# Convolution and Fourier mixing, expert-choice mixture of experts, final RMS norm

A Trainium2 kernel in raw Bass, and a series of changes to it. Each change is traced through the code, then its result is given.

The kernel normalises ten 128-row tiles, projects them with split high and low operands on the tensor engine, mixes them by a short convolution and a Fourier transform, and adds the result to the residual. A router then picks rows for 16 experts, whose units run in a software pipeline: the scalar and vector engines split weights `SPL` units ahead of the tensor engine. Pool and the SP queue move data between DRAM and SBUF. During the last expert the accumulated rows are loaded into `fx`, squared on the scalar engine, scaled on the vector engine and stored, and the last expert's own rows are then written over them by indirect DMA. Every cross-engine order comes from explicit semaphores, such as `f_in`, `fo_ok`, `f_out`, `hTl_ok` and `u_done`.

## The inputs

The reference program's inputs, by name, type and shape:

~~~text
x_prompt: float32 [1, 1024, 1024]
x_sample: float32 [1, 256, 1024]
norm_mix: float32 [1, 1024]
w_in: float32 [1, 1024, 2048]
conv_w: float32 [1, 3, 512]
g_conv: float32 [1, 512]
g_fourier: float32 [1, 512]
w_out: float32 [1, 1024, 1024]
norm_ffn: float32 [1, 1024]
w_router: float32 [1, 1024, 16]
w_gate: float32 [1, 16, 1024, 2816]
w_up: float32 [1, 16, 1024, 2816]
w_down: float32 [1, 16, 2816, 1024]
norm_final: float32 [1024]
~~~

## The kernel

This version passes the check below. Parts that the changes do not touch are left out, as marked.

~~~python
from contextlib import ExitStack
import concourse.bass as bass
import numpy as np
from concourse import mybir
F32 = mybir.dt.float32
F32R = mybir.dt.float32r
U32 = mybir.dt.uint32
ALU = mybir.AluOpType
ACT = mybir.ActivationFunctionType
AX_X = mybir.AxisListType.X
P = 128
D = 1024
SEQ, DEC = 1024, 256
T = SEQ + DEC
TILES = T // P
DH = D // 2
GROUP = 64
KD = D // P
JH = DH // P
E = 16
F = 2816
FB = F // P
HID = 4 * P
NC = F // HID + 1
INS = 4 * NC - 2
CAP, CAPS = 2 * SEQ // E, 2 * DEC // E
C = CAP + CAPS
UNITS = INS + FB // 2
FW = 2 * P
KH = KD // 2
LASTS = [1 + 4 * c for c in range(NC)]
BATCH = ((0, 1), (2, 3), (4, 5))
NB = len(BATCH)
DOWNS = (INS + 6, UNITS - 1)
ENDS = [LASTS[b[-1]] for b in BATCH] + list(DOWNS)
TURNS = [min(n for n in range(len(ENDS)) if ENDS[n] > LASTS[c]) for c in range(NC)]
SAMPLE = NC + len(DOWNS)
UNIT = 2 * D
QS = P // CAPS
DQ = D // QS
RAW = 11
SPL = 3
EPS = 1e-6
HE = SEQ // 4 + 2
HO = SEQ // 4
SE = DEC // 4 + 2
SO = DEC // 4
LARGE = 2 * HE + 2 * HO
SMALL = 2 * SE + 2 * SO
HB = SEQ // 2 // P
AB_T = T
HALF = SEQ // 2
FX = 6
ROWS_STOP = {2: (0, 1, 2), 3: (3, 4, 5)}
ROWS_UNIT = {INS + 8: (6, 7), INS + 9: (8, 9)}
GROUPS = ((0, 4), (4, 8), (8, TILES))
HOME = tuple(t % FX for t in range(TILES))
EARLY = 3
PROJ = 4 * JH
PIECES = TILES // 2
def slot_of(i):
    return (i + RAW - EARLY) % RAW
def build(nc, x, norm_mix, w_in, conv_w, g_conv, g_fourier, w_out, norm_ffn, w_router, w_gate, w_up, w_down,
          norm_final, dft_d, dft_s, out):
    acc = nc.dram_tensor("acc_dram", (T, D), F32).ap()
    xn_d = nc.dram_tensor("xn_dram", (T, D), F32).ap()
    x_t = x.rearrange("(t p) d -> t p d", p=P)
# ... lines 68 to 78 left out
    with ExitStack() as ctx:
        base = 16512
        def at(name, offset, shape, dt=F32):
            return nc.alloc_sbuf_tensor_at(name, shape, dt, offset=base + offset)
        def sem(name):
            return ctx.enter_context(nc.semaphore(name))
        KB = 1024
# ... lines 86 to 100 left out
        VW = T + 4
# ... lines 102 to 146 left out
        GB = 2 * P
# ... lines 148 to 193 left out
        ps = ctx.enter_context(nc.psum_tensor("ps", [P, 8, 512], F32))
        psf = ps[:, :, :].rearrange("p b n -> p (b n)")
        def bank(b, n=1):
            return psf[:, b * 512:(b + n) * 512]
# ... lines 198 to 318 left out
        def blocks(c):
            return 4 if c else 2
# ... lines 321 to 336 left out
        def batch_blocks(b):
            first = first_block(BATCH[b][0])
            return first, sum(blocks(c) for c in BATCH[b])
        def three(eng, o, a_h, a_l, b_h, b_l, first, last):
            eng.matmul(o, a_h, b_h, start=first, stop=False, skip_group_check=True)
            eng.matmul(o, a_h, b_l, start=False, stop=False, skip_group_check=True)
            return eng.matmul(o, a_l, b_h, start=False, stop=last, skip_group_check=True)
        block = ctx.enter_context(nc.Block())
        @block.sync
        def _(sp):
            def load_win(n):
                if n < JH:
                    col = 3 * DH + n * P
                else:
                    j, q = divmod(n - JH, 3)
                    col = (1, 2, 0)[q] * DH + j * P
                sp.dma_start(win_raw[:, n % 2, :, :], win_v[:, :, col:col + P]).then_inc(win_in[n % 2], 16)
            for t in range(2):
                sp.dma_start(xt[:, t, :], x_t[t]).then_inc(raw_in[t], 16)
            sp.dma_start(gmix[:, :], norm_mix[0].rearrange("(k p) -> p k", p=P), allow_slow_non_contiguous=True).then_inc(gmix_in, 16)
            load_win(0)
            for t in range(2, 5):
                sp.dma_start(xt[:, t, :], x_t[t]).then_inc(raw_in[t], 16)
            load_win(1)
            for t in range(5, TILES):
                sp.dma_start(xt[:, t, :], x_t[t]).then_inc(raw_in[t], 16)
            sp.dma_start(gm2[:, 0:JH], g_conv[0].rearrange("(k p) -> p k", p=P), allow_slow_non_contiguous=True).then_inc(const_in, 16)
            sp.dma_start(gm2[:, JH:KD], g_fourier[0].rearrange("(k p) -> p k", p=P), allow_slow_non_contiguous=True).then_inc(const_in, 16)
            for i in range(3):
                sp.dma_start(cw[:, i, :], conv_w[0, i].rearrange("(k p) -> p k", p=P), allow_slow_non_contiguous=True).then_inc(const_in, 16)
            for n in range(2, PROJ):
                sp.wait_ge(winl_ok, n - 1)
                load_win(n)
                if n == 12:
                    sp.wait_ge(nrm_ps, 1)
                    for k in range(JH):
                        sp.dma_start(woc_raw[:, k, :], wout_v[k]).then_inc(woc_in, 16)
            sp.wait_ge(u_done, PROJ - 1)
            sp.wait_ge(winl_ok, PROJ)
            for k in range(JH):
                if k == 2:
                    sp.wait_ge(hT_half, 1)
                sp.dma_start(wof_raw[k][:, :], wout_v[JH + k]).then_inc(wof_in[k // 2], 16)
            def load_unit(e, i):
# ... lines 381 to 389 left out
                else:
# ... lines 391 to 393 left out
                    sp.dma_start(dst, src).then_inc(raw_in[slot_of(i)], 16)
            sp.wait_ge(u_done, PROJ + 1)
            sp.dma_start(gffn[:, :], norm_ffn.partition_broadcast(P)[:, 0, :]).then_inc(gffn_in, 16)
            sp.dma_start(wr[:, :, 0:E], w_router[0].rearrange("(k p) e -> p k e", p=P)).then_inc(gffn_in, 16)
            for s in range(2):
                sp.dma_start(xr[:, s, :], x_t[s]).then_inc(r_in[s], 16)
            sp.wait_ge(nrm_ps, 2)
            for i in range(EARLY):
                load_unit(0, i)
# ... lines 403 to 410 left out
            for s in range(2):
# ... lines 412 to 415 left out
                sp.dma_start(xn_t[t], xn[:, s, :]).then_inc(xn_out[s], 16)
            sp.wait_ge(of_done, TILES + 2)
            def released(i):
                if i < INS:
# ... lines 420 to 434 left out
            for s in range(FX):
                sp.wait_ge(f_out[s], 16 * HOME.count(s))
            sp.wait_ge(z_out, 32)
        @block.gpsimd
        def _(pool):
            for s, n in ((of_done, 2), (x1_ok, 1), (x2_ok, 1), (xn_ok, 2), (nT_ps, 2),
                         (acc_out[0], 16), (acc_out[1], 16), (xn_out[0], 16), (xn_out[1], 16),
                         (yS_ok, 1)):
                pool.sem_inc(s, n)
            pool.memset(ident[:, :], 0.0).then_inc(ident_ok, 1)
            pool.memset(ones[:, :], 1.0).then_inc(ident_ok, 1)
            pool.memset(eps[:, :], EPS).then_inc(ident_ok, 1)
# ... lines 447 to 463 left out
            for j in range(1, JH):
                pool.wait_ge(sqc_ok, j + 1)
                if j > 1:
                    pool.wait_ge(qs_ok, j - 1)
                pool.tensor_tensor(qc[:, :], qc[:, :], sqc[:, :], ALU.add).then_inc(qs_ok, 1)
            def stage_lo(t, s):
                pool.wait_ge(ysh_ok, t * 2 + 2)
# ... lines 471 to 474 left out
            def first_sum(t, s):
                pool.wait_ge(r_in[s], 16 * (t // 2 + 1))
                pool.wait_ge(oc_ok, t + 1)
                pool.tensor_tensor(xr[:, s, :], xr[:, s, :], x1t[:, :], ALU.add).then_inc(x1_ok, 1)
            pool.wait_ge(u_done, PROJ + 1)
            pool.memset(wr[:, :, E:CAPS], 0.0).then_inc(wr_ok, 1)
            pool.wait_ge(ysl_ok, 4)
# ... lines 482 to 527 left out
            def load_rows(t):
                pool.dma_start(fx[t][:, :], acc_t[t]).then_inc(f_in[t % FX], 16)
            def store_rows(t):
                pool.wait_ge(fo_ok, t + 1)
                pool.dma_start(out_t[t], fx[t][:, :]).then_inc(f_out[t % FX], 16)
            pool.wait_ge(added[0], (E - 1) * 16)
            pool.wait_ge(added[1], (E - 1) * 16)
# ... lines 535 to 537 left out
            pool.tensor_copy(cgate[:, 1:2], gateT[:, E + 31:E + 32]).then_inc(cg_ok, 1)
            pool.dma_start(gfin[:, :], norm_final.partition_broadcast(P)).then_inc(gfin_in, 16)
            for q in range(QS):
                pool.dma_start(gfinq[q * CAPS:(q + 1) * CAPS, :],
# ... lines 542 to 546 left out
            pool.wait_ge(p_ok, E * NC)
            pool.wait_ge(pe_unit, (E - 1) * UNITS + INS + 5)
            for t in range(3, FX):
                load_rows(t)
            for t in range(3):
                store_rows(t)
            pool.wait_ge(cg_ok, E * 4)
            pool.wait_ge(fs_ok, 3)
            pool.indirect_dma_start(accP[:, :], None, acc,
                                    bass.IndirectOffsetOnAxis(sidx[:, 0:1], 0)).then_inc(acc_in, 16)
            pool.indirect_dma_start(accS[:, :], None, acc_q,
                                    bass.IndirectOffsetOnAxis(sidx[:, 1:2], 0)).then_inc(acc_in, 16)
            for t in range(3, FX):
                store_rows(t)
            pool.wait_ge(pe_s, (E - 1) * SAMPLE + NC + 1)
            for t in range(FX, TILES):
                load_rows(t)
            for t in range(FX, TILES):
                store_rows(t)
            for s in range(FX):
                pool.wait_ge(f_out[s], 16 * HOME.count(s))
            pool.wait_ge(z_ok, 1)
            pool.indirect_dma_start(out, bass.IndirectOffsetOnAxis(sidx[:, 0:1], 0), accP[:, :], None).then_inc(z_out, 16)
            pool.wait_ge(z_ok, 2)
            pool.indirect_dma_start(out_q, bass.IndirectOffsetOnAxis(sidx[:, 1:2], 0), accS[:, :], None).then_inc(z_out, 16)
        @block.scalar
        def _(act):
            act.wait_ge(ident_ok, 3)
            act.activation(rt2[:, 0:1], eps[:, 0:1], ACT.Sqrt)
            def square_x(t):
# ... lines 577 to 583 left out
            def win_hi(n):
# ... lines 585 to 587 left out
                if n >= 2:
                    act.wait_ge(u_done, n - 1)
                for k in range(KD):
                    last = act.activation(win_h[:, n % 2, k, :], win_raw[:, n % 2, k, :], ACT.Copy, scale=gmix[:, k:k + 1])
                last.then_inc(winh_ok, 1)
            square_x(0)
            square_x(1)
            win_hi(0)
            for t in range(TILES):
# ... lines 597 to 605 left out
                act.activation(hT_h[:, :, t * P:(t + 1) * P],
                               bank((4, 6)[t % 2], 2).rearrange("p (k t) -> p k t", k=KD), ACT.Copy).then_inc(hTh_ok, 1)
            def halves(j):
                u = bank(3 * (j % 2), 3)
                act.wait_ge(u_done, j + 1)
                if j:
                    act.wait_ge(ab_ok, 4 * j)
# ... lines 613 to 631 left out
            def conv_copy(j):
                n = JH + 3 * j
                act.wait_ge(u_done, n + 1)
                if j == 0:
                    act.wait_ge(abl_ok, JH)
# ... lines 637 to 648 left out
            def conv_square(j):
                act.wait_ge(y_ok, j + 1 + (j == JH - 1))
                act.activation((sqc if j else qc)[:, :], yconv[:, j, :], ACT.Square).then_inc(sqc_ok, 1)
            def wo_hi(n):
                if n < JH:
# ... lines 654 to 660 left out
            for n in range(1, PROJ):
# ... lines 662 to 678 left out
                if n == 11:
                    act.wait_ge(nrm_ps, 1)
                    act.activation(rm[:, 1, :], bank(7)[:, 16:16 + TILES], ACT.Sqrt, bias=eps[:, 0:1], scale=1.0 / DH).then_inc(rn_rt, 1)
                if n == 14:
                    for k in range(JH):
                        wo_hi(k)
            def stage_hi(t, s):
                act.wait_ge(of_done, t + 1)
                for h, y in enumerate((yconv, yfour)):
                    if t == 0:
# ... lines 689 to 702 left out
            def part(t):
# ... lines 704 to 706 left out
                act.activation(x1t[:, :], bank(0, 2), ACT.Copy, scale=rn[:, 0, t:t + 1]).then_inc(oc_ok, 1)
            def rows(t, s):
                if t + 1 < TILES:
                    stage_hi(t + 1, 1 - s)
                ends = [n for n in range(3) if t == GROUPS[n][1]]
                if t < TILES and not ends:
                    part(t)
                if t >= 1:
                    act.wait_ge(nT_ps, t + 2)
                    if t > 4:
                        act.wait_ge(lg_ps, (t - 1) // 4)
                    act.activation(xnT[(t - 1) % 4][:, :, :], bank(4, 2).rearrange("p (k t) -> p k t", k=KD),
                                   ACT.Copy).then_inc(nT_ok, 1)
                if t < TILES and ends:
                    part(t)
                for n in ends:
                    group_logits(n)
                    group_exp(n)
                    group_rows(n)
                if t < TILES:
                    act.wait_ge(x2_ok, t + 2)
                    act.wait_ge(xn_out[s], 16 * (t // 2 + 1))
                    act.activation(xn[:, s, :], xr[:, s, :], ACT.Square, accum_out=ss[:, 2 + s:3 + s]).then_inc(ss_ok, 1)
                    act.wait_ge(ss_ok, t + 1)
                    act.activation(rt2[:, s:s + 1], ss[:, 2 + s:3 + s], ACT.Sqrt, bias=eps[:, 0:1], scale=1.0 / D).then_inc(rt_ok, 1)
# ... lines 732 to 736 left out
            wo_hi(JH + 3)
            act.wait_ge(nrm_ps, 2)
            act.activation(rm[:, 0, :], bank(7)[:, 0:TILES], ACT.Sqrt, bias=eps[:, 0:1], scale=1.0 / DH).then_inc(rn_rt, 1)
            for t in range(TILES + 1):
                rows(t, t % 2)
            def split_hi(e, i):
                act.wait_ge(raw_in[slot_of(i)], e * 80 + ((32, 64, 80)[i // RAW] + 16 * (slot_of(i) < TILES)))
                if isinstance(e, int) and e == 0 and i < SPL:
                    act.wait_ge(of_done, TILES + 2)
                else:
                    act.wait_ge(pe_unit, e * UNITS + (i - SPL + 1))
# ... lines 748 to 776 left out
            def row_squares(t):
                act.wait_ge(f_in[t % FX], 16 * (t // FX + 1))
                if t:
                    act.wait_ge(fs_ok, t)
# ... lines 781 to 788 left out
            def expert(e, last):
                for i in range(UNITS):
                    if i in LASTS:
                        silu_p(e, LASTS.index(i))
                    if i == UNITS - 1 and not last:
                        act.wait_ge(pe_unit, e * UNITS + UNITS)
                        act.wait_ge(cg_ok, e * 4 + 4)
                        act.activation(yP[:, :], bank(0, 2), ACT.Copy, scale=cgate[:, 0:1]).then_inc(yP_ok, 1)
                    n = i + SPL
                    if n < UNITS:
                        split_hi(e, n)
                    elif not last:
                        split_hi(e + 1, n - UNITS)
                    if i in ENDS:
                        b = ENDS.index(i)
                        for c in range(NC):
                            if TURNS[c] == b:
                                product_hi(e, c)
                        if 0 < b <= NB:
                            product_s(e, b - 1)
                        if last:
                            for t in ROWS_STOP.get(b, ()):
                                row_squares(t)
                            for t in ROWS_STOP.get(b, ()):
                                row_root(t)
                        if b < NB:
                            silu_s(e, b)
                        if b == NB and not last:
                            gathered_hi(e + 2)
                    if last:
                        for t in ROWS_UNIT.get(i, ()):
                            row_squares(t)
                            row_root(t)
                    if i == UNITS - 1 and not last:
                        act.wait_ge(pe_s, e * SAMPLE + SAMPLE)
                        act.activation(yS[:, :], bank(6)[:, 0:DQ], ACT.Copy, scale=cgate[:, 1:2]).then_inc(yS_ok, 1)
# ... lines 825 to 843 left out
        def _(dve):
            def scale_x(t):
                s = t % 2
                dve.wait_ge(x_rt, t + 1)
                dve.reciprocal(rr[:, s:s + 1], rm[:, 0, s:s + 1]).then_inc(x_r, 1)
                dve.wait_ge(x_r, t + 1)
                if t >= 2:
                    dve.wait_ge(xT_ps, t - 1)
                dve.tensor_scalar(xs[:, s, :], xt[:, t, :], rr[:, s:s + 1], None, ALU.mult).then_inc(xs_ok, 1)
            def win_lo(n):
                dve.wait_ge(winh_ok, n + 1)
                for k in range(KD):
                    last = dve.scalar_tensor_tensor(out=win_l[:, n % 2, k, :], in0=win_raw[:, n % 2, k, :],
                                                    scalar=gmix[:, k:k + 1], in1=win_h[:, n % 2, k, :].bitcast(F32),
                                                    op0=ALU.mult, op1=ALU.subtract)
                last.then_inc(winl_ok, 1)
            dve.wait_ge(gmix_in, 16)
            scale_x(0)
            scale_x(1)
            win_lo(0)
            for t in range(TILES):
                dve.wait_ge(hTh_ok, t + 1)
                hs = slice(t * P, (t + 1) * P)
                dve.tensor_tensor(hT_l[:, :, hs], bank((4, 6)[t % 2], 2).rearrange("p (k t) -> p k t", k=KD),
                                  hT_h[:, :, hs].bitcast(F32), ALU.subtract).then_inc(hTl_ok, 1)
                if t < 2:
                    scale_x(t + 2)
                if t == 3:
                    scale_x(4)
                    win_lo(1)
                if 3 <= t < TILES - 2:
                    scale_x(t + 2)
            def sums_of(j):
                u = bank(3 * (j % 2), 3)
                dve.wait_ge(tmp_ok, 2 * (j + 1))
                if j:
                    dve.wait_ge(abl_ok, j)
                H1, H2 = SEQ // 2, DEC // 2
                for o, u0, t0, w, op in ((0, 0, 0, H1, ALU.add), (H1, 0, 0, H1, ALU.subtract),
                                         (SEQ, SEQ, H1, H2, ALU.add), (SEQ + H2, SEQ, H1, H2, ALU.subtract)):
                    dve.tensor_tensor(sums[:, o:o + w], u[:, u0:u0 + w], tmp[:, t0:t0 + w], op).then_inc(ab_ok, 1)
            def sums_lo(j):
                dve.wait_ge(abh_ok, j + 1)
                dve.tensor_tensor(AB_l[j % 2][:, :], sums[:, :], AB_h[j % 2][:, :].bitcast(F32), ALU.subtract).then_inc(abl_ok, 1)
            def channels_lo(j):
                for p in range(PIECES):
                    dve.wait_ge(Yh_ok, PIECES * j + p + 1)
                    dve.tensor_tensor(Y_l[:, 2 * p:2 * p + 2, :], bank(6 + p % 2).rearrange("p (t c) -> p t c", t=2),
                                      Y_h[:, 2 * p:2 * p + 2, :].bitcast(F32), ALU.subtract).then_inc(Yl_ok, 1)
            def waves(j, i):
                yp = yfour[:, j, 0:SEQ]
                b = bank(6)
                up_, down_, o, w, r0, r1 = (
                    (yp[:, 0:SEQ // 2 + 1:2], yp[:, SEQ - 2:SEQ // 2:-2], 0, SEQ // 4 + 1, 1, SEQ // 4),
                    (yp[:, 1:SEQ // 2:2], yp[:, SEQ - 1:SEQ // 2:-2], HE, SEQ // 4, 0, SEQ // 4))[i]
                dve.wait_ge(qcp_ok, 4 * j + i + 1)
                dve.tensor_tensor(up_, b[:, 0:w], qcp[:, o:o + w], ALU.subtract).then_inc(yf_ok, 1)
                dve.tensor_tensor(down_, b[:, r0:r1], qcp[:, o + r0:o + r1], ALU.add).then_inc(yf_ok, 1)
            def short_waves(j):
# ... lines 903 to 906 left out
                H = DEC // 4
# ... lines 908 to 912 left out
            def gated(j):
# ... lines 914 to 919 left out
                else:
                    dve.wait_ge(ty_ok, 2 * j)
                dve.wait_ge(u_done, n + 1)
                dve.wait_ge(uc_ok, j + 1)
                dve.tensor_tensor(v[:, 1:SEQ + 1], u[:, 0:SEQ], uc[:, 0:SEQ], ALU.mult)
                dve.tensor_tensor(v[:, SEQ + 3:T + 3], u[:, SEQ:T], uc[:, SEQ:T], ALU.mult).then_inc(v_ok, 1)
            def taps(j):
# ... lines 927 to 929 left out
                for i in (1, 2):
                    dve.scalar_tensor_tensor(out=tc[:, :], in0=v[:, i:i + T + 2], scalar=cw[:, i, j:j + 1],
                                             in1=tc[:, :], op0=ALU.mult, op1=ALU.add).then_inc(ty_ok, 1)
                    dve.wait_ge(ty_ok, j * 2 + i)
            def conv_out(j, t0, t1):
                n = JH + 3 * j + 2
                u = bank(3 * (n % 2), 3)
                dve.wait_ge(u_done, n + 1 + (t0 > 0))
                if j == 0:
                    dve.wait_ge(ds_done, 3 * JH)
# ... lines 940 to 990 left out
            def group_share(n):
# ... lines 992 to 997 left out
                dve.tensor_tensor(aff[:, 2, a:b, :], aff[:, 1, a:b, :], mx[:, a:b].unsqueeze(2).broadcast_to([P, b - a, E]),
                                  ALU.mult).then_inc(sx_ok[n], 1)
            def top(h, first, count):
                A, v, idx = ((A0, v0, i0), (A1, v1, i1))[h]
                dve.wait_ge(A_ok[h], 1)
                for r in range(first, first + count):
                    n = E
                    if h == 1 and r >= (CAP - CAPS) // 8:
                        n = 48
                        dve.wait_ge(A_ok[2], 1)
                    rs = slice(8 * r, 8 * r + 8)
                    if r:
                        dve.wait_ge(top_ok[h], 3 * r)
                    dve.max(v[0:n, rs], A[0:n, :]).then_inc(top_ok[h], 1)
                    dve.wait_ge(top_ok[h], 3 * r + 1)
                    dve.max_index(idx[0:n, rs], v[0:n, rs], A[0:n, :]).then_inc(top_ok[h], 1)
                    if r < CAP // 8 - 1:
                        dve.wait_ge(top_ok[h], 3 * r + 2)
                        dve.match_replace(A[0:n, :], v[0:n, rs], A[0:n, :], -2.0).then_inc(top_ok[h], 1)
            def second_sum(t, s):
                dve.wait_ge(x1_ok, t + 2)
                dve.wait_ge(of_done, t + 3)
                dve.scalar_tensor_tensor(out=xr[:, s, :], in0=bank(2, 2), scalar=rn[:, 1, t:t + 1],
                                         in1=xr[:, s, :], op0=ALU.mult, op1=ALU.add).then_inc(x2_ok, 1)
# ... lines 1022 to 1030 left out
            def group_logits(n):
# ... lines 1032 to 1034 left out
                dve.wait_ge(lg_ok, n + 1)
            def rows(t, s, early, mid, between, late, after):
                if early:
                    top(*early)
                if mid:
                    top(*mid)
                for n in range(2):
                    if t == GROUPS[n][1]:
                        group_logits(n)
                        group_shift(n)
                        if between:
                            top(*between)
                        group_share(n)
                if late:
                    top(*late)
                second_sum(t, s)
                if after:
                    top(*after)
                normed(t, s)
# ... lines 1054 to 1065 left out
            normed(0, 0)
            dve.memset(A1[:, :], -1.0).then_inc(pad_rt, 1)
            dve.memset(v1[:, :], 0.0)
            dve.memset(i1[:, :], 0)
            dve.memset(vals[:, :], 0.0)
            dve.memset(idxf[:, :], 0.0)
            dve.memset(qidxf[:, :], 0.0)
            for q in range(QS):
                dve.memset(qoff[32:48, q * CAPS:(q + 1) * CAPS], float(QS * SEQ + q)).then_inc(pad_rt, 1)
            for t in range(1, 4):
                rows(t, t % 2, None, None, None, None, None)
            rows(4, 0, None, None, None, None, (0, 0, 1))
            rows(5, 1, (0, 1, 3), None, None, (0, 4, 1), (0, 5, 1))
            rows(6, 0, (0, 6, 2), None, None, (0, 8, 1), (0, 9, 1))
            rows(7, 1, (0, 10, 3), None, None, (0, 13, 1), (0, 14, 1))
            top(0, 15, 1)
            dve.wait_ge(top_ok[0], CAP // 8 * 3 - 1)
            dve.tensor_scalar(i0f[:, :], i0[:, :], -float(HALF), None, ALU.add).then_inc(cast_ok, 1)
            rows(8, 0, None, None, None, None, (1, 0, 1))
            rows(9, 1, (1, 1, 3), None, None, (1, 4, 1), (1, 5, 1))
            top(1, 6, 3)
            group_logits(2)
            group_shift(2)
            top(1, 9, 1)
            group_share(2)
            top(1, 10, 6)
            dve.wait_ge(top_ok[1], CAP // 8 * 3 - 1)
            dve.wait_ge(pad_rt, 1 + QS)
            back = slice(CAP - 1, None, -1)
            dve.tensor_copy(i1f[:, :], i1[:, :]).then_inc(cast_ok, 1)
            dve.tensor_tensor(keep[:, :], v0[:, :], v1[0:E, back], ALU.is_ge).then_inc(pick_ok, 1)
# ... lines 1097 to 1136 left out
                                      ALU.mult).then_inc(pS_ok, 1)
            def product_lo(e, c):
                dve.wait_ge(gh_ok, e * NC + (c + 1))
                f, w = first_block(c), blocks(c)
                gb = g[:, f * GB:(f + w) * GB].rearrange("p (b n) -> p b n", b=w)
                dve.tensor_tensor(gb[:, :, 0:P], turned(c), gb.bitcast(F32)[:, :, P:2 * P], ALU.subtract).then_inc(gl_ok, 1)
            def row_scale(t):
                if t == 0:
                    dve.wait_ge(gfin_in, 16 * (1 + QS))
                dve.wait_ge(frt_ok, t + 1)
                dve.reciprocal(frr[:, t:t + 1], fss[:, TILES + t:TILES + t + 1]).then_inc(fr_ok, 1)
                dve.wait_ge(fr_ok, t + 1)
                dve.scalar_tensor_tensor(out=fx[t][:, :], in0=fx[t][:, :], scalar=frr[:, t:t + 1], in1=gfin[:, :],
                                         op0=ALU.mult, op1=ALU.mult).then_inc(fo_ok, 1)
            def adder():
                dve.tensor_tensor(same[:, 0:CAPS], ident[:, 0:CAPS], ident[:, CAPS:2 * CAPS], ALU.add).then_inc(same_ok, 1)
                for q in range(2, QS):
                    dve.wait_ge(same_ok, q - 1)
                    dve.tensor_tensor(same[:, 0:CAPS], same[:, 0:CAPS], ident[:, q * CAPS:(q + 1) * CAPS], ALU.add).then_inc(same_ok, 1)
                dve.wait_ge(same_ok, QS - 1)
                for q in range(1, QS):
                    dve.tensor_copy(same[:, q * CAPS:(q + 1) * CAPS], same[:, 0:CAPS]).then_inc(same_ok, 1)
            def expert(e, last):
                for i in range(UNITS):
                    if i in LASTS:
                        product(e, LASTS.index(i))
                    n = i + SPL
                    if n < UNITS:
                        split_lo(e, n)
                    elif not last:
                        split_lo(e + 1, n - UNITS)
                    if i in ENDS:
                        b = ENDS.index(i)
                        for c in range(NC):
                            if TURNS[c] == b:
                                product_lo(e, c)
                        if last:
                            for t in ROWS_STOP.get(b, ()):
                                row_scale(t)
                        if b < NB:
                            product_s(e, b)
                        if b == NB and not last:
                            gathered_lo(e + 2)
                    if last:
                        if i == 0:
                            adder()
                        for t in ROWS_UNIT.get(i, ()):
                            row_scale(t)
# ... lines 1185 to 1212 left out
        def _(pe):
            def turn_x(t):
                pe.wait_ge(xs_ok, t + 1)
                if t >= 2:
                    pe.wait_ge(hTl_ok, t - 1)
                for k in range(KD):
                    last = pe.transpose(bank((4, 6)[t % 2], 2)[:, k * P:(k + 1) * P], xs[:, t % 2, k * P:(k + 1) * P], ident[:, :])
                last.then_inc(xT_ps, 1)
            def project(n, t0, t1, between=None):
                u = bank(3 * (n % 2), 3)
                for k in range(KD):
                    for i, (w, h) in enumerate(((win_h, hT_h), (win_h, hT_l), (win_l, hT_h))):
                        for a in range(t0, t1, 512):
                            b = min(a + 512, t1)
                            last = pe.matmul(u[:, a:b], w[:, n % 2, k, :], h[:, k, a:b],
                                             start=(k == 0 and i == 0), stop=(k == KD - 1 and i == 2), skip_group_check=True)
                    if n == PROJ - 1 and t1 == T and k == JH - 1:
                        last.then_inc(hT_half, 1)
                    if k == KD - 1 and (t1 == T or n == PROJ - 1):
                        last.then_inc(u_done, 1)
                    if between is not None:
                        between(k)
            def project_ahead(n, t0, t1, tiles, turns):
                u = bank(3 * n, 3)
                pe.wait_ge(hTh_ok, tiles)
                for i, (w, h) in enumerate(((win_h, hT_h), (win_l, hT_h), (win_h, hT_l))):
                    if i == 0:
                        pe.wait_ge(winh_ok, n + 1)
                    elif i == 1:
                        pe.wait_ge(winl_ok, n + 1)
                    else:
                        pe.wait_ge(hTl_ok, tiles)
                    for k in range(KD):
                        last = pe.matmul(u[:, t0:t1], w[:, n, k, :], h[:, k, t0:t1], start=(k == 0 and i == 0),
                                         stop=(k == KD - 1 and i == 2), skip_group_check=True)
                        if (i, k) in turns:
                            turn_x(turns[i, k])
                if t1 == T:
                    last.then_inc(u_done, 1)
            def channels(j, p):
                if p == 0:
                    pe.wait_ge(abl_ok, j + 1)
                    if j:
                        pe.wait_ge(yf_ok, 8 * j)
                    else:
                        pe.wait_ge(dd_in, 16)
                if p >= 2:
                    pe.wait_ge(Yl_ok, PIECES * j + p - 1)
                for i in range(2):
                    ts = slice((2 * p + i) * P, (2 * p + i + 1) * P)
                    last = three(pe, bank(6 + p % 2)[:, i * 2 * P:(i + 1) * 2 * P], AB_h[j % 2][:, ts], AB_l[j % 2][:, ts],
                                 dd[:, 0, :], dd[:, 1, :], True, True)
                last.then_inc(dd_done, 1)
            def waves(j, i):
                if i == 0:
                    pe.wait_ge(Yl_ok, PIECES * (j + 1))
                    if j == 0:
                        pe.wait_ge(tab_in, 48)
                else:
                    pe.wait_ge(yf_ok, 8 * j + 2 * i)
                if i < 2:
                    for trig in range(2):
                        w = (HE, HO)[i]
                        o = i * 2 * HE + trig * w
                        cs = slice(trig * P, (trig + 1) * P)
                        for b in range(HB):
                            y = i * HB + b
                            last = three(pe, bank(6 + trig)[:, 0:w], Y_h[:, y, cs], Y_l[:, y, cs],
                                         tab_h[:, b, o:o + w], tab_l[:, b, o:o + w], b == 0, b == HB - 1)
                else:
                    for n in range(2):
                        for trig in range(2):
                            w = (SE, SO)[n]
                            o = n * 2 * SE + trig * w
                            cs = slice(trig * P, (trig + 1) * P)
                            y = 2 * HB + n
                            last = three(pe, bank(6)[:, o:o + w], Y_h[:, y, cs], Y_l[:, y, cs],
                                         tsm[:, 0, o:o + w], tsm[:, 1, o:o + w], True, True)
                last.then_inc(ds_done, 1)
            def norm_sums(q, col):
                for t in range(TILES):
                    last = pe.matmul(bank(7)[:, col + t:col + t + 1], q[:, t * P:(t + 1) * P], ones[:, 0:1],
                                     start=True, stop=True)
                last.then_inc(nrm_ps, 1)
            pe.wait_ge(ident_ok, 4)
            for t in range(2):
                turn_x(t)
            project_ahead(0, 0, 256, 2, {(0, 7): 2, (1, 7): 3})
            project_ahead(0, 256, 512, 4, {})
            project_ahead(1, 0, 512, 4, {(0, 4): 4, (1, 3): 5, (2, 2): 6, (2, 7): 7})
            project_ahead(0, 512, 1024, 8, {(0, 1): 8, (1, 0): 9})
            project_ahead(0, 1024, T, TILES, {})
            project(1, 512, 1024)
            project(1, 1024, T)
            def posts(n):
                def after(k):
                    if 3 <= n < 3 + JH and k < 3:
                        waves(n - 3, k)
                    if 2 <= n < 2 + JH and k >= 3:
                        channels(n - 2, k - 3)
                    if n == 10 and k == 3:
                        pe.wait_ge(qf_ok, 1)
                        norm_sums(qf, 16)
                return after
            for n in range(2, PROJ):
                pe.wait_ge(winl_ok, n + 1)
                if n - 2 < JH:
                    pe.wait_ge(ab_ok, 4 * (n - 1))
                else:
                    j, q = divmod(n - 2 - JH, 3)
# ... lines 1323 to 1325 left out
                else:
                    project(n, 0, 512)
                    project(n, 512, T)
            def half(t, s, h, done, between=()):
                wh, wl = ((woc_h, woc_l), (wof_h, wof_l))[h]
                for k in range(JH):
                    if k in between:
                        between[k]()
                    for n in range(2):
                        cs = slice(n * 512, (n + 1) * 512)
                        last = three(pe, bank(2 * h + n), ysh[s][:, JH * h + k, :], ysl[s][:, JH * h + k, :],
                                     wh[:, k, cs], wl[:, k, cs], k == 0, k == JH - 1)
                last.then_inc(done, 1)
            def rows_turned(t):
                pe.wait_ge(xn_ok, t + 3)
                if t:
                    pe.wait_ge(nT_ok, t)
                for k in range(KD):
                    last = pe.transpose(bank(4, 2)[:, k * P:(k + 1) * P], xn[:, t % 2, k * P:(k + 1) * P], ident[:, :])
                last.then_inc(nT_ps, 1)
            def router(n):
                a, b = GROUPS[n]
                pe.wait_ge(wr_ok, 1)
                pe.wait_ge(nT_ok, b)
                if n:
                    pe.wait_ge(lg_ok, n)
                for k in range(KD):
                    for t in range(a, b):
                        q = t - a
                        last = pe.matmul(bank(6)[q * CAPS:(q + 1) * CAPS, 0:P], wr[:, k, :], xnT[t % 4][:, k, :],
                                         start=k == 0, stop=k == KD - 1, skip_group_check=True)
                last.then_inc(lg_ps, 1)
            def logits_turned(n):
                pe.wait_ge(lgT_ok, n + 1)
                pe.transpose(bank(6)[:, P:2 * P], lgT[:, :], ident[:, :]).then_inc(lt_ps, 1)
            def rows(t, s):
                pe.wait_ge(ysl_ok, t * 2 + 1)
                if t:
                    pe.wait_ge(oc_ok, t)
                half(t, s, 0, oc_done)
                if t == 0:
                    pe.wait_ge(qs_ok, JH - 1)
                    pe.wait_ge(rn_rt, 1)
                    norm_sums(qc, 0)
                    pe.wait_ge(wol_ok, KD)
                else:
                    rows_turned(t - 1)
                pe.wait_ge(ysl_ok, t * 2 + 2)
                pe.wait_ge(x2_ok, t + 1)
                ends = [n for n in range(2) if t == GROUPS[n][1]]
                half(t, s, 1, of_done, {1: lambda: router(ends[0]), 2: lambda: logits_turned(ends[0])} if ends else {})
                for n in ends:
                    group_turned(n)
            def idle_turns(count):
                for _ in range(count):
                    pe.transpose(bank(0)[:, 0:P], ident[:, :], ident[:, :])
            def group_turned(n):
                a, b = GROUPS[n]
                pe.wait_ge(sx_ok[n], 5)
                pe.wait_ge(rn_rt, 2)
                if n:
                    pe.wait_ge(A_ok[n - 1], 1)
                for t in range(a, b):
                    last = pe.transpose(bank(7)[0:E, (t - a) * P:(t - a + 1) * P], aff[:, 2, t, :], ident[:, :])
                last.then_inc(aT_ps[n], 1)
            pe.wait_ge(wol_ok, JH)
            pe.wait_ge(y_ok, JH)
            rows(0, 0)
            pe.wait_ge(y_ok, JH + 1)
            pe.wait_ge(gffn_in, 32)
# ... lines 1396 to 1405 left out
            pe.transpose(bank(3)[:, 48:96], idxf[:, :], ident[0:48, 0:48])
            pe.transpose(bank(3)[:, 96:144], qidxf[:, :], ident[0:48, 0:48]).then_inc(lists_ps, 1)
            def gathered(n):
                pe.wait_ge(xg_in[0], n * 16)
                for k in range(KD):
                    last = pe.transpose(bank(4, 2)[:, k * P:(k + 1) * P], xg[:, k * P:(k + 1) * P], ident[:, :])
                last.then_inc(xg_ps, 1)
                pe.wait_ge(xg_in[1], n * 16)
                for h in range(2):
                    last = pe.transpose(bank(2)[:, h * P:(h + 1) * P], xgs[:, h * P:(h + 1) * P], ident[:, :])
                last.then_inc(xgs_ps, 1)
# ... lines 1417 to 1477 left out
            def expert(e, last_expert):
                later = not (isinstance(e, int) and e == 0)
                for i in range(UNITS):
                    pe.wait_ge(sl_ok, e * UNITS + (i + 1))
                    if i == 0:
                        pe.wait_ge(xTl_ok, e + 1)
                        if later:
                            pe.wait_ge(gs_ok, e * NB)
                    if i == first_unit(2) and later:
                        pe.wait_ge(yP_ok, e)
                    if i < INS:
                        prompt_in(e, i)
                    else:
                        f = 2 * (i - INS) + 1
                        pe.wait_ge(gl_ok, e * NC + (min(c for c in range(NC) if first_block(c) + blocks(c) > f) + 1))
                        prompt_down(e, i)
                    if i not in ENDS:
                        continue
                    b = ENDS.index(i)
                    for c in range(NC):
                        if TURNS[c] == b:
                            turn(e, c)
                    if b == 1 and later:
                        pe.wait_ge(yS_ok, e + 1)
                    if 0 < b <= NB:
                        turn_s(e, b - 1)
                    if b == NB and not last_expert:
                        gathered(e + 2)
                    if b == 0:
                        pe.wait_ge(xTs_ok, e + 1)
                    if b < NB:
                        for n, c in enumerate(BATCH[b]):
                            sample_in(e, c, n)
                    else:
                        first = INS if b == NB else ENDS[b - 1] + 1
                        f = 2 * (i - INS) + 1
                        pe.wait_ge(gs_ok, e * NB + (min(n for n in range(NB) if sum(batch_blocks(n)) > f) + 1))
                        sample_down(e, first, i)
            idle_turns(40)
            gathered(1)
            idle_turns(10)
            expert(0, False)
            with nc.Fori(1, E - 1, engines=(pe.engine,), hint_back_edge=True) as e:
                expert(e, False)
            expert(E - 1, True)
            pe.wait_ge(same_ok, 2 * QS - 2)
            pe.wait_ge(z_sq, 2)
            pe.matmul(bank(7)[:, 0:1], same[:, :], zss[:, 1:2], start=True, stop=True).then_inc(z_ps, 1)
def split12(a):
    a = a.astype(np.float32)
    bits = a.view(np.uint32).astype(np.uint64)
    hi = (((bits + 0x800) >> 12) << 12).astype(np.uint32).view(np.float32)
    return hi, a - hi
def tables():
    k = np.arange(GROUP)
# ... lines 1533 to 1547 left out
_INS = ["norm_mix", "w_in", "conv_w", "g_conv", "g_fourier", "w_out", "norm_ffn", "w_router", "w_gate", "w_up",
        "w_down", "norm_final"]
def kernel(**inputs):
# ... lines 1551 to 1559 left out
    for name, a in named.items():
        arrays[f"in_{name}_dram"] = a
        args[name] = nc.dram_tensor(f"in_{name}_dram", a.shape, mybir.dt.from_np(a.dtype), kind="ExternalInput").ap()
    args["out"] = nc.dram_tensor("out_0_dram", (T, D), F32, kind="ExternalOutput").ap()
# ... lines 1564 to 1568 left out
~~~

## The check

Each version is built for the chip and then run in the instruction-level simulator with its race detector on. The run must end, and the outputs must be finite and agree with the reference within bounds. A version can fail by a data race (a PSUM bank conflict among them), a semaphore race, a deadlock, NaN or inf, wrong values, a read of memory that it has not written, or a refusal by the build. The simulator fills memory that was never written with NaN and refuses most reads of bytes that still belong to an earlier tile.

## Change 1, to the kernel above

~~~diff
--- before.py
+++ after.py
@@ -51,8 +51,8 @@
 AB_T = T
 HALF = SEQ // 2
 FX = 6
-ROWS_STOP = {2: (0, 1, 2), 3: (3, 4, 5)}
-ROWS_UNIT = {INS + 8: (6, 7), INS + 9: (8, 9)}
+ROWS_STOP = {2: (0, 1, 2)}
+ROWS_UNIT = {INS + 7: (3, 4, 5), INS + 8: (6, 7), INS + 9: (8, 9)}
 GROUPS = ((0, 4), (4, 8), (8, TILES))
 HOME = tuple(t % FX for t in range(TILES))
 EARLY = 3
@@ -556,12 +556,10 @@
                                     bass.IndirectOffsetOnAxis(sidx[:, 0:1], 0)).then_inc(acc_in, 16)
             pool.indirect_dma_start(accS[:, :], None, acc_q,
                                     bass.IndirectOffsetOnAxis(sidx[:, 1:2], 0)).then_inc(acc_in, 16)
-            for t in range(3, FX):
-                store_rows(t)
             pool.wait_ge(pe_s, (E - 1) * SAMPLE + NC + 1)
             for t in range(FX, TILES):
                 load_rows(t)
-            for t in range(FX, TILES):
+            for t in range(3, TILES):
                 store_rows(t)
             for s in range(FX):
                 pool.wait_ge(f_out[s], 16 * HOME.count(s))
@@ -1075,10 +1073,10 @@
             for t in range(1, 4):
                 rows(t, t % 2, None, None, None, None, None)
             rows(4, 0, None, None, None, None, (0, 0, 1))
-            rows(5, 1, (0, 1, 3), None, None, (0, 4, 1), (0, 5, 1))
-            rows(6, 0, (0, 6, 2), None, None, (0, 8, 1), (0, 9, 1))
-            rows(7, 1, (0, 10, 3), None, None, (0, 13, 1), (0, 14, 1))
-            top(0, 15, 1)
+            rows(5, 1, (0, 1, 3), None, None, None, (0, 4, 1))
+            rows(6, 0, (0, 5, 3), None, None, None, (0, 8, 1))
+            rows(7, 1, (0, 9, 3), None, None, None, (0, 12, 1))
+            top(0, 13, 3)
             dve.wait_ge(top_ok[0], CAP // 8 * 3 - 1)
             dve.tensor_scalar(i0f[:, :], i0[:, :], -float(HALF), None, ALU.add).then_inc(cast_ok, 1)
             rows(8, 0, None, None, None, None, (1, 0, 1))
@@ -1289,14 +1287,20 @@
                             last = three(pe, bank(6)[:, o:o + w], Y_h[:, y, cs], Y_l[:, y, cs],
                                          tsm[:, 0, o:o + w], tsm[:, 1, o:o + w], True, True)
                 last.then_inc(ds_done, 1)
-            def norm_sums(q, col):
-                for t in range(TILES):
+            def norm_sums(q, col, a=0, b=TILES):
+                for t in range(a, b):
                     last = pe.matmul(bank(7)[:, col + t:col + t + 1], q[:, t * P:(t + 1) * P], ones[:, 0:1],
                                      start=True, stop=True)
-                last.then_inc(nrm_ps, 1)
+                if b == TILES:
+                    last.then_inc(nrm_ps, 1)
+            def idle_turns(count):
+                for _ in range(count):
+                    pe.transpose(bank(0)[:, 0:P], ident[:, :], ident[:, :])
             pe.wait_ge(ident_ok, 4)
+            idle_turns(20)
             for t in range(2):
                 turn_x(t)
+            idle_turns(6)
             project_ahead(0, 0, 256, 2, {(0, 7): 2, (1, 7): 3})
             project_ahead(0, 256, 512, 4, {})
             project_ahead(1, 0, 512, 4, {(0, 4): 4, (1, 3): 5, (2, 2): 6, (2, 7): 7})
@@ -1306,8 +1310,9 @@
             project(1, 1024, T)
             def posts(n):
                 def after(k):
-                    if 3 <= n < 3 + JH and k < 3:
-                        waves(n - 3, k)
+                    at = (0, 2, 4) if n == 2 + JH else (0, 1, 2)
+                    if 3 <= n < 3 + JH and k in at:
+                        waves(n - 3, at.index(k))
                     if 2 <= n < 2 + JH and k >= 3:
                         channels(n - 2, k - 3)
                     if n == 10 and k == 3:
@@ -1363,22 +1368,23 @@
                 if t:
                     pe.wait_ge(oc_ok, t)
                 half(t, s, 0, oc_done)
+                ends = [n for n in range(2) if t == GROUPS[n][1]]
                 if t == 0:
                     pe.wait_ge(qs_ok, JH - 1)
                     pe.wait_ge(rn_rt, 1)
-                    norm_sums(qc, 0)
                     pe.wait_ge(wol_ok, KD)
+                    between = {0: lambda: norm_sums(qc, 0, 0, 2), 1: lambda: norm_sums(qc, 0, 2, 6),
+                               2: lambda: norm_sums(qc, 0, 6, TILES)}
+                elif ends:
+                    rows_turned(t - 1)
+                    between = {1: lambda: router(ends[0]), 2: lambda: logits_turned(ends[0])}
                 else:
-                    rows_turned(t - 1)
+                    between = {3: lambda: rows_turned(t - 1)}
                 pe.wait_ge(ysl_ok, t * 2 + 2)
                 pe.wait_ge(x2_ok, t + 1)
-                ends = [n for n in range(2) if t == GROUPS[n][1]]
-                half(t, s, 1, of_done, {1: lambda: router(ends[0]), 2: lambda: logits_turned(ends[0])} if ends else {})
+                half(t, s, 1, of_done, between)
                 for n in ends:
                     group_turned(n)
-            def idle_turns(count):
-                for _ in range(count):
-                    pe.transpose(bank(0)[:, 0:P], ident[:, :], ident[:, :])
             def group_turned(n):
                 a, b = GROUPS[n]
                 pe.wait_ge(sx_ok[n], 5)
~~~

The change moves final rows 3 to 5 and their stores later, regroups the `top` rounds, spreads `waves`, `norm_sums` and `rows_turned` between matmul steps, and adds early `idle_turns`. Two things are to be checked: whether `fx[6]` to `fx[9]` are free when `load_rows` fills them without a preceding `fo_ok` wait for rows 3 to 5, and whether every wait inside `rows_turned` can be met from within `half`.

`load_rows(t)` fills `fx[t]` and adds 16 to `f_in[t % FX]`. With `FX = 6`, tiles 3 and 9 have separate entries of `fx` but share `f_in[3]`. The scalar engine's `row_squares(3)` waits for `f_in[3]` >= 16 and now stands at unit `INS + 7` = 29. Before `load_rows(9)`, Pool waits for `fo_ok` >= 3, `fs_ok` >= 3 and `pe_s` at `NC + 1`, the first down stop, unit 28. Unit 28 needs splits made in iteration 25. The `fo_ok` >= 4 wait of `store_rows(3)` now comes after the load.

`rows_turned(t - 1)` waits for `xn_ok` >= t + 2 and `nT_ok` >= t - 1. The first needs row t - 1, whose `second_sum` waits for `of_done` >= t + 2, that is, for second halves 0 to t - 1. The second needs copies of transposes issued in earlier rows. Those waits can be met.

The first place breaks: the raise of `f_in[3]` from 16 to 32 is not ordered after the wait for 16. The Trainium skill's DMA page says that two transfers in flight on one semaphore can satisfy a wait before the first has landed, so row 3 can be read stale.

Verdict: it fails with a semaphore race.

Result: the version failed with a semaphore race.

~~~text
SemaphoreRace: Activation (I-2037) waits for semaphore $232 f_in3 >= 16, which can be met by Pool (I-853) (incremented it to 16) and also by Pool (I-874) (incremented it to 32): on hardware the wait may pass after either.
~~~

## Change 2, to the kernel above

~~~diff
--- before.py
+++ after.py
@@ -51,8 +51,8 @@
 AB_T = T
 HALF = SEQ // 2
 FX = 6
-ROWS_STOP = {2: (0, 1, 2), 3: (3, 4, 5)}
-ROWS_UNIT = {INS + 8: (6, 7), INS + 9: (8, 9)}
+ROWS_STOP = {2: (0, 1, 2)}
+ROWS_UNIT = {INS + 7: (3, 4, 5), INS + 8: (6, 7), INS + 9: (8, 9)}
 GROUPS = ((0, 4), (4, 8), (8, TILES))
 HOME = tuple(t % FX for t in range(TILES))
 EARLY = 3
@@ -556,8 +556,6 @@
                                     bass.IndirectOffsetOnAxis(sidx[:, 0:1], 0)).then_inc(acc_in, 16)
             pool.indirect_dma_start(accS[:, :], None, acc_q,
                                     bass.IndirectOffsetOnAxis(sidx[:, 1:2], 0)).then_inc(acc_in, 16)
-            for t in range(3, FX):
-                store_rows(t)
             pool.wait_ge(pe_s, (E - 1) * SAMPLE + NC + 1)
             for t in range(FX, TILES):
                 load_rows(t)
@@ -1075,10 +1073,10 @@
             for t in range(1, 4):
                 rows(t, t % 2, None, None, None, None, None)
             rows(4, 0, None, None, None, None, (0, 0, 1))
-            rows(5, 1, (0, 1, 3), None, None, (0, 4, 1), (0, 5, 1))
-            rows(6, 0, (0, 6, 2), None, None, (0, 8, 1), (0, 9, 1))
-            rows(7, 1, (0, 10, 3), None, None, (0, 13, 1), (0, 14, 1))
-            top(0, 15, 1)
+            rows(5, 1, (0, 1, 3), None, None, None, (0, 4, 1))
+            rows(6, 0, (0, 5, 3), None, None, None, (0, 8, 1))
+            rows(7, 1, (0, 9, 3), None, None, None, (0, 12, 1))
+            top(0, 13, 3)
             dve.wait_ge(top_ok[0], CAP // 8 * 3 - 1)
             dve.tensor_scalar(i0f[:, :], i0[:, :], -float(HALF), None, ALU.add).then_inc(cast_ok, 1)
             rows(8, 0, None, None, None, None, (1, 0, 1))
@@ -1306,8 +1304,9 @@
             project(1, 1024, T)
             def posts(n):
                 def after(k):
-                    if 3 <= n < 3 + JH and k < 3:
-                        waves(n - 3, k)
+                    at = (0, 2, 4) if n == 2 + JH else (0, 1, 2)
+                    if 3 <= n < 3 + JH and k in at:
+                        waves(n - 3, at.index(k))
                     if 2 <= n < 2 + JH and k >= 3:
                         channels(n - 2, k - 3)
                     if n == 10 and k == 3:
@@ -1363,6 +1362,7 @@
                 if t:
                     pe.wait_ge(oc_ok, t)
                 half(t, s, 0, oc_done)
+                ends = [n for n in range(2) if t == GROUPS[n][1]]
                 if t == 0:
                     pe.wait_ge(qs_ok, JH - 1)
                     pe.wait_ge(rn_rt, 1)
~~~

The change scales final rows 3 to 5 at a later unit, removes one loop of `store_rows` calls, regroups the `top` rounds, respaces `waves` in one projection, and computes `ends` earlier. Two things are to be checked: whether the `store_rows` calls bring every `f_out[s]` to `16 * HOME.count(s)`, and whether the `top` calls for half 0 run each round once and in order.

`HOME` is (0, 1, 2, 3, 4, 5, 0, 1, 2, 3), so the closing waits ask 32 of `f_out[0]` to `f_out[3]` and 16 of `f_out[4]` and `f_out[5]`. The calls left are `store_rows` for 0 to 2 and 6 to 9. `f_out[3]` ends at 16, and `f_out[4]` and `f_out[5]` at 0, so those waits on Pool and SP cannot be met.

Half 0 has `CAP // 8` = 16 rounds. The calls take 0, then 1 to 3 and 4, 5 to 7 and 8, 9 to 11 and 12, and 13 to 15: each once, in order, with `top_ok[0]` at 47.

An earlier fault is met first. `load_rows(3)` and `load_rows(9)` both raise `f_in[3]`. The removed `store_rows(3)` waited for `fo_ok` >= 4, hence for row 3 to be scaled. Now Pool reaches `load_rows(9)` after `fo_ok` >= 3, `fs_ok` >= 3 and the `pe_s` stop of unit 28, while `row_squares(3)` waits for `f_in[3]` >= 16 at unit 29. Either load can meet that wait: a semaphore race, ahead of the `f_out` waits.

Verdict: it fails with a semaphore race.

Result: the version failed with a semaphore race.

~~~text
SemaphoreRace: Activation (I-2031) waits for semaphore $232 f_in3 >= 16, which can be met by Pool (I-853) (incremented it to 16) and also by Pool (I-874) (incremented it to 32): on hardware the wait may pass after either.
~~~

## Change 3, to the kernel above

~~~diff
--- before.py
+++ after.py
@@ -866,8 +866,9 @@
                 hs = slice(t * P, (t + 1) * P)
                 dve.tensor_tensor(hT_l[:, :, hs], bank((4, 6)[t % 2], 2).rearrange("p (k t) -> p k t", k=KD),
                                   hT_h[:, :, hs].bitcast(F32), ALU.subtract).then_inc(hTl_ok, 1)
-                if t < 2:
-                    scale_x(t + 2)
+                if t == 1:
+                    scale_x(2)
+                    scale_x(3)
                 if t == 3:
                     scale_x(4)
                     win_lo(1)
@@ -1146,7 +1147,7 @@
                 dve.wait_ge(frt_ok, t + 1)
                 dve.reciprocal(frr[:, t:t + 1], fss[:, TILES + t:TILES + t + 1]).then_inc(fr_ok, 1)
                 dve.wait_ge(fr_ok, t + 1)
-                dve.scalar_tensor_tensor(out=fx[t][:, :], in0=fx[t][:, :], scalar=frr[:, t:t + 1], in1=gfin[:, :],
+                dve.scalar_tensor_tensor(out=fx[t % FX][:, :], in0=fx[t % FX][:, :], scalar=frr[:, t:t + 1], in1=gfin[:, :],
                                          op0=ALU.mult, op1=ALU.mult).then_inc(fo_ok, 1)
             def adder():
                 dve.tensor_tensor(same[:, 0:CAPS], ident[:, 0:CAPS], ident[:, CAPS:2 * CAPS], ALU.add).then_inc(same_ok, 1)
~~~

The change issues `scale_x(2)` and `scale_x(3)` together after the second tile's `hT_l` subtraction, and makes `row_scale` index `fx` by `t % FX`. Two things are to be checked: whether `hTh_ok` can reach 2 before `scale_x(2)` has incremented `x_r` and `xs_ok`, and whether `fx[t % FX]` is the buffer that `load_rows` fills and `store_rows` sends for every `t`.

`hTh_ok` reaches 2 when the scalar engine copies tile 1 out of `bank(6, 2)`, which `turn_x(1)` writes. `turn_x(1)` waits for `xs_ok` >= 2, and `scale_x(0)` and `scale_x(1)` stand before the loop. `scale_x(2)` and `scale_x(3)` then wait for `xT_ps` >= 1 and 2, both already raised by `turn_x(0)` and `turn_x(1)`. `turn_x(2)` is issued after those, and its wait for `xs_ok` >= 3 is met by `scale_x(2)`. This place costs a delay and breaks no wait.

`load_rows(t)` fills `fx[t]` and `store_rows(t)` sends `fx[t]`, for t up to 9. The modulus is on the semaphores `f_in[t % FX]` and `f_out[t % FX]`; the buffers are indexed by tile, and `load_rows(6)` follows `store_rows(0)` without an `f_out` wait, as separate buffers allow. With `FX = 6`, `row_scale(6)` to `row_scale(9)` now multiply `fx[0]` to `fx[3]`.

Each still adds 1 to `fo_ok`, so `store_rows(6)` passes `fo_ok` >= 7 and sends `fx[6]` as loaded from `acc_t[6]`. Tiles 6 to 9 leave without the reciprocal root and without `gfin`: the last quarter of the prompt and the short sequence carry unnormalised sums, except in the rows that the last expert's indirect DMA writes over.

Verdict: it gives wrong values.

Result: the version gave wrong values.

~~~text
output 0 (1, 1024, 1024): relative error 2.265e+00 (under 2e-2 is asked for); farthest at (0, 845, 443): 76.6715087890625 for 10.82861042022705
output 1 (1, 256, 1024): relative error 4.314e+00 (under 2e-2 is asked for); farthest at (0, 28, 753): 81.70719146728516 for 12.739058494567871
~~~

## Change 4, to the kernel above

~~~diff
--- before.py
+++ after.py
@@ -1297,11 +1297,22 @@
             pe.wait_ge(ident_ok, 4)
             for t in range(2):
                 turn_x(t)
-            project_ahead(0, 0, 256, 2, {(0, 7): 2, (1, 7): 3})
-            project_ahead(0, 256, 512, 4, {})
-            project_ahead(1, 0, 512, 4, {(0, 4): 4, (1, 3): 5, (2, 2): 6, (2, 7): 7})
-            project_ahead(0, 512, 1024, 8, {(0, 1): 8, (1, 0): 9})
-            project_ahead(0, 1024, T, TILES, {})
+            def more_x(at_k):
+                def after(k):
+                    if k in at_k:
+                        turn_x(at_k[k])
+                return after
+            pe.wait_ge(winl_ok, 1)
+            pe.wait_ge(hTl_ok, 2)
+            project(0, 0, 256, more_x({1: 2, 4: 3}))
+            pe.wait_ge(hTl_ok, 4)
+            project(0, 256, 512, more_x({4: 4}))
+            pe.wait_ge(winl_ok, 2)
+            project(1, 0, 512, more_x({0: 5, 3: 6, 6: 7}))
+            pe.wait_ge(hTl_ok, 8)
+            project(0, 512, 1024, more_x({0: 8, 3: 9}))
+            pe.wait_ge(hTl_ok, TILES)
+            project(0, 1024, T)
             project(1, 512, 1024)
             project(1, 1024, T)
             def posts(n):
@@ -1513,9 +1524,9 @@
                         f = 2 * (i - INS) + 1
                         pe.wait_ge(gs_ok, e * NB + (min(n for n in range(NB) if sum(batch_blocks(n)) > f) + 1))
                         sample_down(e, first, i)
-            idle_turns(40)
+            idle_turns(26)
             gathered(1)
-            idle_turns(10)
+            idle_turns(24)
             expert(0, False)
             with nc.Fori(1, E - 1, engines=(pe.engine,), hint_back_edge=True) as e:
                 expert(e, False)
~~~

The change replaces the `project_ahead` calls with `project` calls that have explicit waits and `turn_x` calls placed by `k`, and redistributes the idle transposes around `gathered(1)`. Two things are to be checked: whether the `winl_ok` and `hTl_ok` waits cover every operand that each `project` call reads, and whether each `turn_x` can have its `xs_ok` and `hTl_ok` counts met at its new place.

`win_lo(n)` waits for `winh_ok` >= n + 1, and each `hT_l` subtraction waits for `hTh_ok` of its tile, so `winl_ok` and `hTl_ok` also cover the high halves. Columns 0:256 need tiles 0 and 1 (`hTl_ok` >= 2), 256:512 need tiles 2 and 3 (4), 512:1024 need tiles to 7 (8), and 1024:T need all ten. `winl_ok` >= 2 precedes projection 1. Its columns from 512 on use banks 4 and 5, and come after `hTl_ok` >= `TILES`, when every transposed tile has been read out.

`turn_x(2)` and `turn_x(3)` need `scale_x(2)` and `scale_x(3)`, which follow subtractions 0 and 1. `turn_x(4)` and `turn_x(5)` need the two scalings after subtraction 3, which needs `turn_x(3)`, already issued; `win_lo(1)` lies between them. For t from 6 to 9, `scale_x(t)` follows subtraction t - 2, which needs `turn_x(t - 2)`, already issued. `turn_x(t)`'s own wait, `hTl_ok` >= t - 1, names that same subtraction.

The transposes write banks 4 to 7 while the sums build in banks 0, 3 and 1, so no `start` clears a partial sum. The idle transposes still total 50, into bank 0, and in the kernel above ten of them already stand between `gathered(1)` and `expert(0, False)`.

Verdict: it passes the check.

Result: the version passed the check.

## Change 5, to the kernel above

~~~diff
--- before.py
+++ after.py
@@ -561,7 +561,7 @@
             pool.wait_ge(pe_s, (E - 1) * SAMPLE + NC + 1)
             for t in range(FX, TILES):
                 load_rows(t)
-            for t in range(FX, TILES):
+            for t in range(3, TILES):
                 store_rows(t)
             for s in range(FX):
                 pool.wait_ge(f_out[s], 16 * HOME.count(s))
~~~

The change starts the last `store_rows` loop at tile 3 in place of tile `FX`. Two things are to be checked: whether all writes to any one row block `out_t[t]` are ordered with each other, and whether the `f_out` waits guarantee that every `store_rows` transfer has landed before the indirect writes into `out` and `out_q` begin.

`store_rows(t)` copies `fx[t]` into `out_t[t]`, adds 16 to `f_out[t % FX]` and waits only for `fo_ok` >= t + 1. The loop `for t in range(3, FX)` already stores tiles 3 to 5, and the changed loop stores them again. The second `store_rows(3)` finds `fo_ok` >= 4 already true, and Pool's `f_out` waits stand after the loop. The Trainium skill's DMA page says that on one queue a later descriptor may finish while an earlier one has not finished writing; only the completion semaphore orders them. The two writes to `out_t[3]` are therefore unordered. `row_scale(3)` runs once, so this pair carries equal bytes and alone would not harm a chip.

`f_out[3]` now gets 48 against a wait for 32, and `f_out[4]` and `f_out[5]` get 32 against 16. The wait on `f_out[3]` can pass on the two stores of tile 3 while the store of tile 9 is in flight, and that store can then land over rows that the indirect DMA into `out_q` has written. That would harm a chip.

The second `store_rows(3)` comes earlier in Pool's order, so the data race on `out_t[3]` is met first.

Verdict: it fails with a data race.

Result: the version failed with a data race.

~~~text
RaceCondition: Single-core race (core 0)
WRITE(out_0_dram) without proper synchronization with prior op WRITE(out_0_dram) that updates f_out3 to 16, but this WRITE only waited on f_out3 >= 0. Both are SDMA packets (numbered per (queue, engine) ring, over the whole run, in the order their producers registered them): prior is packets on SWDGE queue 0 (qPoolDynamic) engines 0,1,2,3,4,5,6,7,8,9,10,11,12,13,14,15 (#82 on engine 0); current is packets on SWDGE queue 0 (qPoolDynamic) engines 0,1,2,3,4,5,6,7,8,9,10,11,12,13,14,15 (#89 on engine 0): same ring (engine 0), but no packet from #82 up to (not including) #89 carries DMB or WB, and  [cut]
[cut]
~~~
